# Transformer layers with latent attention, product-key experts and gated mixing

A Trainium2 kernel in Tile, and a series of changes to it. Each change is traced through the code, then its result is given.

The kernel queues its large products as steps in `strm`: `GStep` for plain gemms, `UStep` and `VStep` for the two expert matrices. `prep` loads weights through `raw` tiles and splits them into high and low parts in `wh` and `wl`, and `mm` issues three TensorE products per pair into PSUM banks tagged "acc" or "ms". Side work such as top-k, gates and transposes sits in generators that `bg` advances between steps, paid from a cost budget. `xt` holds the transposed activations, and `PT` holds expert gates and activations, its last rows being lent first to `pq2` and `skT`. Tile derives the waits from reads and writes in code order and gives each tile a slot of its tag at its first write.

## The inputs

The reference program's inputs, by name, type and shape:

~~~text
x: float32 [1, 256, 2048]
p: float32 [1, 1, 256, 256]
positions: int32 [1, 256]
mix_norm_gain: float32 [1, 2048]
w_in: float32 [1, 2048, 2112]
w_pool: float32 [1, 4, 256, 256]
pool_scale: float32 [1, 1024]
q_lat_gain: float32 [1, 512]
kv_lat_gain: float32 [1, 512]
w_uq: float32 [1, 512, 1536]
w_ukv: float32 [1, 512, 2048]
q_norm_gain: float32 [1, 192]
k_norm_gain: float32 [1, 192]
w_out: float32 [1, 2048, 2048]
ffn_norm_gain: float32 [1, 2048]
w_pq: float32 [1, 2048, 2048]
sub_k1: float32 [1, 8, 128, 128]
sub_k2: float32 [1, 8, 128, 128]
expert_u: float32 [1, 16384, 2048]
expert_v: float32 [1, 16384, 2048]
ple_norm_gain: float32 [1, 2048]
w_ple_gate: float32 [1, 2048, 2048]
w_ple_proj: float32 [1, 256, 2048]
norm_g_2: float32 [1, 2048]
w_in_2: float32 [1, 2048, 11264]
q_norm_g_2: float32 [1, 128]
k_norm_g_2: float32 [1, 128]
sgu_norm_g_2: float32 [1, 128]
w_spatial_2: float32 [1, 8, 128, 128]
b_spatial_2: float32 [1, 8, 128]
w_proj_a_2: float32 [1, 1024, 2048]
w_proj_b_2: float32 [1, 1024, 2048]
w_out_2: float32 [1, 2048, 2048]
~~~

## The kernel

This version passes the check below. Parts that the changes do not touch are left out, as marked.

~~~python
import math
from contextlib import ExitStack
import numpy as np
import concourse.bass as bass
import concourse.tile as tile
from concourse import mybir
from concourse._compat import with_exitstack
from concourse.masks import make_identity
F32 = mybir.dt.float32
F32R = mybir.dt.float32r
BF16 = mybir.dt.bfloat16
I32 = mybir.dt.int32
U32 = mybir.dt.uint32
AF = mybir.ActivationFunctionType
OP = mybir.AluOpType
AX = mybir.AxisListType.X
EPS = 1e-6
GC1 = math.sqrt(2.0 / math.pi)
GC3 = GC1 * 0.044715
NEG = -3.0e38
FH = 64
class Background:
    def __init__(self):
        self.gens, self.credit = [], 0.0
    def add(self, g):
        self.gens.append(g)
    def one(self):
        if not self.gens:
            return 0.0
        try:
            c = next(self.gens[0])
            return 1.0 if c is None else c
        except StopIteration:
            self.gens.pop(0)
            return 0.0
    def run(self, budget):
        self.credit = min(self.credit, 0.0) + budget
        while self.credit > 0 and self.gens:
            self.credit -= self.one()
    def drain(self):
        while self.gens:
            self.one()
        self.credit = 0.0
class Stream:
    def __init__(self):
        self.steps, self.ip, self.im = [], 0, 0
    def prep(self):
        while self.ip < len(self.steps) and self.ip <= self.im + self.steps[self.ip].la:
            self.steps[self.ip].prep()
            self.ip += 1
    def adv(self, n, bg=None, budget=1.0):
        for _ in range(n):
            self.prep()
            self.steps[self.im].mm()
            self.im += 1
            if bg is not None:
                bg.run(budget)
def pipelined(stages, n, cost):
    for i in range(n + len(stages) - 1):
        for s in reversed(range(len(stages))):
            if 0 <= i - s < n:
                stages[s](i - s)
        yield cost
@with_exitstack
def tile_kernel(ctx: ExitStack, tc: tile.TileContext, A, out, dbg=None):
    nc = tc.nc
    V, S, T, G, SP = nc.vector, nc.scalar, nc.tensor, nc.gpsimd, nc.sync
    PS = bass.MemoryType.PSUM
    dbg = dbg or {}
    const = ctx.enter_context(tc.tile_pool(name="const", bufs=1))
    wp = ctx.enter_context(tc.tile_pool(name="wp", bufs=1))
    xp = ctx.enter_context(tc.tile_pool(name="xp", bufs=1))
    psp = ctx.enter_context(tc.tile_pool(name="psp", bufs=4, space=PS))
    ctx.enter_context(tc.manual_schedule())
    def raw_tile():
        return wp.tile([128, 2048], F32, tag="raw", name="raw", bufs=3)
    def wh_tile():
        return wp.tile([128, 512], F32R, tag="wh", name="wh", bufs=8)
    def wl_tile():
        return wp.tile([128, 512], F32R, tag="wl", name="wl", bufs=8)
    def bank(tag):
        return psp.tile([128, 512], F32, tag=tag, name=tag)
    def dump(name, ap):
        if name in dbg:
            SP.dma_start(dbg[name], ap)
    def split(hi, lo, src):
        S.activation(hi, src, AF.Copy)
        V.tensor_tensor(lo, src, hi.bitcast(F32), op=OP.subtract)
    def split_scaled(hi, lo, src, col):
        S.activation(hi, src, AF.Copy, scale=col)
        V.scalar_tensor_tensor(lo, src, col, hi.bitcast(F32), op0=OP.mult, op1=OP.subtract)
    def rsqrt(y, m, n):
        ti = const.tile([128, 16], I32, tag="rs_i", name="rs_i", bufs=2)
        b = const.tile([128, 16], F32, tag="rs_b", name="rs_b", bufs=2)
# ... lines 95 to 101 left out
    def rms_r(y, ssq, n, inv):
        m = const.tile([128, 16], F32, tag="rs_m", name="rs_m", bufs=2)[:, :n]
        V.tensor_scalar(m, ssq, inv, EPS, op0=OP.mult, op1=OP.add)
        rsqrt(y, m, n)
    h = const.tile([128, 2, 2048], F32, name="h")
    ident = const.tile([128, 128], F32, name="ident")
    make_identity(nc, ident)
    gc = const.tile([128, 92], F32, name="gc")
    gst = const.tile([16, 128], F32, name="gst")
# ... lines 111 to 118 left out
    def gains_gen():
        g2t = const.tile([76, 128], F32, name="gst2")
        r0 = 0
        for name, ap, n in (
            ("ffn", A["ffn_norm_gain"][0].rearrange("(k p) -> k p", p=128), 16),
            ("ple", A["ple_norm_gain"][0].rearrange("(k p) -> k p", p=128), 16),
            ("n2", A["norm_g_2"][0].rearrange("(k p) -> k p", p=128), 16),
            ("pool", A["pool_scale"][0].rearrange("(k p) -> k p", p=128), 8),
            ("qlat", A["q_lat_gain"][0].rearrange("(k p) -> k p", p=128), 4),
# ... lines 128 to 137 left out
        for _ in range(6):
            yield 1.5
        pt = bank("ms")
        T.transpose(pt[:, :76], g2t, ident[:76, :76])
        S.activation(gc[:, 16:92], pt[:, :76], AF.Copy)
        yield 0.3
    def gcol(name, k=0):
        return gc[:, cols[name] + k:cols[name] + k + 1]
    def bcast(ap, n):
        return bass.AP(tensor=ap.tensor, offset=ap.offset, ap=[[0, 128], [1, n]])
    junk = const.tile([128, 512], BF16, name="junk")
    strm = Stream()
    bg = Background()
    class GStep:
        def __init__(self, g, k):
            self.g, self.k = g, k
            self.la = 2 if len(g.chunks) < 3 else 1
        def prep(self):
            g, k = self.g, self.k
            if k % g.kper == 0:
                n = min(g.kper, g.nk - k)
                raw = raw_tile()[:, :n * g.ncols].rearrange("p (k c) -> p k c", k=n)
                src = g.W[(g.k0 + k) * 128:(g.k0 + k + n) * 128, g.col0:g.col0 + g.ncols]
                SP.dma_start(raw, src.rearrange("(k p) c -> p k c", p=128))
                g.raw = raw
            raw = g.raw[:, k % g.kper, :]
            self.w = []
            for c0, sz in g.chunks:
                hi, lo = wh_tile()[:, :sz], wl_tile()[:, :sz]
                split(hi, lo, raw[:, c0:c0 + sz])
                self.w.append((hi, lo))
        def mm(self):
            g, k = self.g, self.k
            if k == 0:
                g.acc = [[bank(g.tags[c]) for c in range(len(g.chunks))] for tb in range(2)]
            first, last = k == 0, k == g.nk - 1
            for tb in range(2):
                xh, xl = g.lhs(k, tb)
                for c, (c0, sz) in enumerate(g.chunks):
                    hi, lo = self.w[c]
                    o = g.acc[tb][c][:, :sz]
                    T.matmul(o, xh, hi, start=first, stop=False)
                    T.matmul(o, xh, lo, start=False, stop=False)
# ... lines 181 to 189 left out
    C1024 = [(0, 512), (512, 512)]
    def gemm(W, nk, col0, chunks, lhs, evac, k0=0, kper=2, tags=("acc", "acc", "ms"), after=None):
        g = Group()
        g.W, g.nk, g.col0, g.chunks, g.lhs, g.evac, g.k0, g.kper, g.tags, g.after = (
            W, nk, col0, chunks, lhs, evac, k0, kper, tags, after)
        g.ncols = sum(s for _, s in chunks)
        for k in range(nk):
            strm.steps.append(GStep(g, k))
    xt = {}
    def new_xt():
        xt["h"] = xp.tile([128, 16, 256], F32R, tag="xh", name="xh")
        xt["l"] = xp.tile([128, 16, 256], F32R, tag="xl", name="xl")
    def lhs_pair(hi, lo):
        return lambda k, tb: (hi()[:, k, tb * 128:(tb + 1) * 128], lo()[:, k, tb * 128:(tb + 1) * 128])
    lhs_x = lhs_pair(lambda: xt["h"], lambda: xt["l"])
    def transposed(src, col, hi, lo, j, n=2):
# ... lines 206 to 211 left out
        for kk in range(n):
            k = n * j + kk
            split_scaled(hi[:, k, :], lo[:, k, :], pt[:, kk * 256:(kk + 1) * 256], col(k))
    def xt_gen(gname, j0, j1):
        for j in range(j0, j1):
            transposed(h, lambda k: gcol(gname, k), xt["h"], xt["l"], j)
            yield
    def flat(t):
        return t.rearrange("p a b -> p (a b)")
    def small(name, n):
        return const.tile([128, n], F32, name=name)
    ssp = {n: const.tile([128, 2, 4], F32, name=f"ss_{n}") for n in ("mix", "ffn", "ple", "n2")}
    rr = {n: small(f"r_{n}", 2) for n in ("mix", "ffn", "ple", "n2")}
    def square_part(name, tb, c0):
        S.activation(junk, h[:, tb, c0:c0 + 512], AF.Square, accum_out=ssp[name][:, tb, c0 // 512:c0 // 512 + 1])
    def finish_r(name):
        ss = const.tile([128, 2], F32, tag="ss2", name="ss2", bufs=2)
        V.tensor_reduce(ss, ssp[name], AX, OP.add)
        rms_r(rr[name], ss, 2, 1.0 / 2048)
    p1 = ExitStack()
    mx = p1.enter_context(tc.tile_pool(name="mx", bufs=1))
    def m8(shape, dt=F32, name="m8"):
        return mx.tile(shape, dt, tag="m8", name=name, bufs=7)
    lat = m8([128, 2, 1024], name="lat")
    krope = mx.tile([128, 2, 64], F32, name="krope")
    xpool = m8([128, 2, 1024], name="xpool")
    band = m8([128, 4, 384], name="band")
    r_lat = mx.tile([128, 4], F32, name="r_lat")
    L = {}
    tabs = {n: mx.tile([128, 2, 64], F32, name=n) for n in ("qc", "qs", "kc", "ks")}
    def ev_lat(tb, c0, sz, ps):
        r = rr["mix"][:, tb:tb + 1]
        n = min(sz, 1024 - c0)
        S.activation(lat[:, tb, c0:c0 + n], ps[:, :n], AF.Copy, scale=r)
        if n < sz:
            S.activation(krope[:, tb], ps[:, n:sz], AF.Copy, scale=r)
    def ev_pool(tb, c0, sz, ps):
        S.activation(xpool[:, tb, c0:c0 + sz], ps, AF.Copy, scale=rr["mix"][:, tb:tb + 1])
    def ev_q(i):
        def f(tb, c0, sz, ps):
            S.activation(L["q"][tb].rearrange("p h d -> p (h d)")[:, 768 * i + c0:768 * i + c0 + sz], ps, AF.Copy,
                         scale=r_lat[:, tb:tb + 1])
        return f
    def ev_kv(base):
        def f(tb, c0, sz, ps):
            S.activation(L["kv"][:, tb].rearrange("p h d -> p (h d)")[:, base + c0:base + c0 + sz], ps, AF.Copy,
                         scale=r_lat[:, 2 + tb:3 + tb])
        return f
    def ev_h(base, ss=None):
        def f(tb, c0, sz, ps):
            d = h[:, tb, base + c0:base + c0 + sz]
            V.tensor_tensor(d, ps, d, op=OP.add)
            if ss:
                square_part(ss, tb, base + c0)
        return f
    gemm(A["w_in"][0], 16, 1024, [(0, 384), (384, 352), (736, 352)], lhs_x, ev_lat, kper=1)
    C512 = [(0, 512)]
    def ev_pool_at(base):
        return lambda tb, c0, sz, ps: ev_pool(tb, base + c0, sz, ps)
    gemm(A["w_in"][0], 16, 0, C512, lhs_x, ev_pool_at(0), kper=4)
# ... lines 272 to 289 left out
    def setup_gen():
        rg = mx.tile([128, 2, 64], F32, name="rg")
        G.dma_start(rg[:, 0], bcast(A["q_norm_gain"][0, 128:192], 64))
        G.dma_start(rg[:, 1], bcast(A["k_norm_gain"][0, 128:192], 64))
        posi = mx.tile([128, 2], I32, name="posi")
        G.dma_start(posi, A["positions"][0].rearrange("(b p) -> p b", p=128))
        inv = mx.tile([128, 32], F32, name="inv")
# ... lines 297 to 319 left out
        posf = mx.tile([128, 2], F32, name="posf")
        V.tensor_copy(posf, posi)
        ang = mx.tile([128, 2, 32], F32, name="ang")
# ... lines 323 to 325 left out
        MAGIC = 12582912.0
# ... lines 327 to 329 left out
        trig = mx.tile([128, 2, 2, 32], F32, name="trig")
        kk = mx.tile([128, 2, 32], F32, name="kk")
# ... lines 332 to 353 left out
    def mixstat_gen():
        for c in range(4):
            for tb in range(2):
                square_part("mix", tb, c * 512)
                yield 0.5
        finish_r("mix")
        yield 1.5
# ... lines 361 to 370 left out
    ssl = mx.tile([128, 6], F32, name="ssl")
# ... lines 372 to 396 left out
    L["kv"] = mx.tile([128, 2, 8, 256], F32, name="kv")
    def pool_gen():
        dT = xp.tile([128, 8, 256], F32, tag="xh", name="dT")
        wpool = L["wpool"]
        yp = xp.tile([128, 2, 8, 256], F32R, tag="xl", name="yp")
# ... lines 402 to 423 left out
    qkr = {n: mx.tile([128, 4, 256], F32, name=n) for n in ("qTr", "kTr")}
    rqk = {n: mx.tile([128, 2, 8], F32, name=n) for n in ("rq", "rk")}
    ssh = mx.tile([128, 2, 8], F32, name="ssh")
    sqp = mx.tile([128, 8, 64], F32, name="sqp")
    def sumsq(src, n):
        for tb in range(2):
            for hd in range(8):
                S.activation(junk[:, :n], src[tb][:, hd, 0:n], AF.Square, accum_out=ssh[:, tb, hd:hd + 1])
            yield 0.5
    def rotate(dst, x, ct, st, tmp):
        n = x.shape[1]
        cb = ct[:, None, :].to_broadcast([128, n, 64])
        sb = st[:, None, :].to_broadcast([128, n, 64])
        V.tensor_tensor(dst, x, cb, op=OP.mult)
        V.tensor_tensor(tmp, x, sb, op=OP.mult)
        V.tensor_tensor(dst[:, :, 0:32], dst[:, :, 0:32], tmp[:, :, 32:64], op=OP.subtract)
        V.tensor_tensor(dst[:, :, 32:64], dst[:, :, 32:64], tmp[:, :, 0:32], op=OP.add)
    def nope_T(dst, src, colname, hd):
        pt = bank("ms")
        for i in range(2):
            for tb in range(2):
                T.transpose(pt[:, i * 256 + tb * 128:i * 256 + (tb + 1) * 128], src[tb][:, hd + i, 0:128], ident)
        S.activation(dst[:, hd:hd + 2, :].rearrange("p a b -> p (a b)"), pt, AF.Copy, scale=gcol(colname))
    def rope_T(dst, rot, j):
        pt = bank("ms")
        for i in range(2):
            for tb in range(2):
                T.transpose(pt[:, i * 256 + tb * 128:i * 256 + (tb + 1) * 128],
                            rot[:, tb, 4 * j + 2 * i:4 * j + 2 * i + 2, :].rearrange("p a b -> p (a b)"), ident)
        V.tensor_copy(dst[:, 2 * j:2 * j + 2, :].rearrange("p a b -> p (a b)"), pt)
# ... lines 454 to 472 left out
    krot = mx.tile([128, 2, 64], F32, name="krot")
# ... lines 474 to 500 left out
    mask1 = mx.tile([128, 256], F32, name="mask1")
    G.memset(mask1, 0.0)
    G.memset(mask1[0:64, 192:256], -1e30)
    def softmax(pool, s, ps, rcol, mask, n):
        V.scalar_tensor_tensor(s[:, :n], ps, rcol, mask[:, 256 - n:256], op0=OP.mult, op1=OP.add)
        nm = pool.tile([128, 2], F32, tag="nm", name="nm", bufs=6)
        V.tensor_reduce(nm[:, 0:1], s[:, :n], AX, OP.max, negate=True)
        return nm
    def softmax2(s, nm, n):
        S.activation(s[:, :n], s[:, :n], AF.Exp, bias=nm[:, 0:1], accum_out=nm[:, 1:2])
        V.reciprocal(nm[:, 1:2], nm[:, 1:2])
        S.activation(s[:, :n], s[:, :n], AF.Copy, scale=nm[:, 1:2])
    def probs_T(pool, s0, s1):
        pt = bank("ms")
        T.transpose(pt[:, 0:128], s0[:, 0:128], ident)
        T.transpose(pt[:, 128:256], s1[:, 0:128], ident)
        T.transpose(pt[:, 256:384], s1[:, 128:256], ident)
        pT = pool.tile([128, 384], F32, tag="pT", name="pT", bufs=2)
        S.activation(pT, pt[:, 0:384], AF.Copy)
        return pT
    odone = [0]
    def att_gen():
        rq, kv = rqk["rq"], L["kv"]
        sv, nv, pv = {}, {}, {}
        def scores(hd):
# ... lines 526 to 533 left out
            sv[hd] = [mx.tile([128, 256], F32, tag=f"s{tb}", name=f"s{tb}", bufs=3) for tb in range(2)]
            nv[hd] = [softmax(mx, sv[hd][tb], ps[:, tb * 256:tb * 256 + 128 * (tb + 1)], rq[:, tb, hd:hd + 1], mask1,
                              128 * (tb + 1)) for tb in range(2)]
        def exps(hd):
            for tb in range(2):
                softmax2(sv[hd][tb], nv[hd][tb], 128 * (tb + 1))
        def probs(hd):
            pv[hd] = probs_T(mx, *sv[hd])
        def outs(hd):
            po = bank("ms")
            T.matmul(po[:, 0:256], kv[:, 0, hd, 128:256], pv[hd][:, 0:256], start=True, stop=False)
            T.matmul(po[:, 128:256], kv[:, 1, hd, 128:256], pv[hd][:, 256:384], start=False, stop=True)
            split(ot["h"][:, hd, :], ot["l"][:, hd, :], po[:, 0:256])
            odone[0] = hd + 1
# ... lines 548 to 583 left out
    tk = p2.enter_context(tc.tile_pool(name="tk", bufs=1))
    big = p2.enter_context(tc.tile_pool(name="big", bufs=1))
    PT = big.tile([128, FH, 256], F32, name="PT")
    pq2 = [PT[:, FH - 24 + 8 * i:FH - 16 + 8 * i, :].rearrange("p a b -> p (a b)").rearrange("p (b c) -> p b c", b=2)
           for i in range(2)]
    skT = PT[:, FH - 8:FH, :].rearrange("p a b -> p (a b)").rearrange("p (s n) -> p s n", s=16)
    def t1(dt, name):
        return tk.tile([128, 256], dt, tag="t1", name=name, bufs=5)
    def g2(shape, dt=F32, name="g2"):
        return tk.tile(shape, dt, tag="g2", name=name, bufs=5)
    iota = tk.tile([128, 16], F32, name="iota")
    G.iota(iota, pattern=[[1, 16]], base=0, channel_multiplier=0, allow_small_or_imprecise_dtypes=True)
    r_bc = tk.tile([128, 256], F32, name="r_bc")
    iota8 = tk.tile([128, 128, 8], BF16, name="iota8")
    G.iota(iota8, pattern=[[1, 128], [0, 8]], base=0, channel_multiplier=0, allow_small_or_imprecise_dtypes=True)
    eT = tk.tile([128, 2, 256], BF16, name="eT")
    gT = tk.tile([128, 3, 256], BF16, name="gT")
    vsel2 = [tk.tile([128, 8, 16], F32, name=f"vsel{s}") for s in range(2)]
    i122 = [[tk.tile([128, 8, 16], F32, name=f"i{s}{b}") for s in range(2)] for b in range(2)]
    csel2 = [tk.tile([128, 8, 16], U32, name=f"csel{s}") for s in range(2)]
    esel = [tk.tile([128, 128], F32, name=f"e{s}") for s in range(2)]
    gsel = tk.tile([128, 128], F32, name="gsel")
    PP = {}
    def ev_pq(i):
        def f(tb, c0, sz, ps):
            S.activation(pq2[i][:, tb, c0:c0 + sz], ps, AF.Copy, scale=rr["ffn"][:, tb:tb + 1])
        return f
    for i in range(2):
        gemm(A["w_pq"][0], 16, 1024 * i, C1024, lhs_x, ev_pq(i))
    state = {"fdone": 0, "tdone": 0}
    class UStep:
        def __init__(self, half, f):
            self.half, self.f = half, f
            self.la = 0 if half and not f else 1
        def prep(self):
            e = (self.half * FH + self.f) * 128
            raw = raw_tile()[:, 0:2048]
            SP.dma_start(raw, A["expert_u"][0, e:e + 128, :])
            self.u = []
            for q in range(4):
                pt = bank("ms")
                for i in range(4):
                    k = 4 * q + i
                    T.transpose(pt[:, i * 128:(i + 1) * 128], raw[:, k * 128:(k + 1) * 128], ident)
                hi, lo = wh_tile(), wl_tile()
                split(hi, lo, pt)
                self.u.append((hi, lo))
        def mm(self):
            acc = bank("acc")[:, 0:256]
            for k in range(16):
                hi, lo = self.u[k // 4]
                c = slice((k % 4) * 128, (k % 4 + 1) * 128)
                T.matmul(acc, hi[:, c], xt["h"][:, k, :], start=(k == 0), stop=False)
                T.matmul(acc, hi[:, c], xt["l"][:, k, :], start=False, stop=False)
                T.matmul(acc, lo[:, c], xt["h"][:, k, :], start=False, stop=(k == 15))
            u_finish()
            a = t1(F32, "ga")
            S.activation(a, acc, AF.Square)
            S.activation(a, a, AF.Copy, scale=GC3, bias=GC1)
            V.tensor_tensor(a, a, acc, op=OP.mult)
            pend.append((self.f, acc, a))
    pend = []
    def u_finish():
        if not pend:
            return
        f, x, a = pend.pop()
        S.activation(a, a, AF.Tanh)
        td = state["tdone"]
        if td:
            V.scalar_tensor_tensor(a[:, :td], a[:, :td], 1.0, x[:, :td], op0=OP.add, op1=OP.mult)
            V.tensor_tensor(PT[:, f, :td], a[:, :td], PT[:, f, :td], op=OP.mult)
        if td < 256:
            V.scalar_tensor_tensor(PT[:, f, td:], a[:, td:], 1.0, x[:, td:], op0=OP.add, op1=OP.mult)
        state["fdone"] = f + 1
    class VStep:
        la = 1
        acc = None
        def __init__(self, half, f):
            self.half, self.f = half, f
        def prep(self):
            e = (self.half * FH + self.f) * 128
            raw = raw_tile()[:, 0:2048]
            SP.dma_start(raw, A["expert_v"][0, e:e + 128, :])
            ph = t1(F32R, "ph")
            pl = t1(F32R, "pl")
            split(ph, pl, PT[:, self.f, :])
            self.p = (ph, pl)
            self.w = []
            for c in range(4):
                hi, lo = wh_tile(), wl_tile()
                split(hi, lo, raw[:, c * 512:(c + 1) * 512])
                self.w.append((hi, lo))
        def mm(self):
            first, last = self.f == 0, self.f == FH - 1
            if first:
                VStep.acc = [[bank("acc" if tb == 0 else "ms") for c in range(4)] for tb in range(2)]
            ph, pl = self.p
            for tb in range(2):
                t = slice(tb * 128, (tb + 1) * 128)
                for c in range(4):
                    o = VStep.acc[tb][c]
                    T.matmul(o, ph[:, t], self.w[c][0], start=first, stop=False)
                    T.matmul(o, ph[:, t], self.w[c][1], start=False, stop=False)
                    T.matmul(o, pl[:, t], self.w[c][0], start=False, stop=last)
            if last:
                for tb in range(2):
                    for c in range(4):
                        d = h[:, tb, c * 512:(c + 1) * 512]
                        V.tensor_tensor(d, VStep.acc[tb][c], d, op=OP.add)
                        if self.half == 1:
                            square_part("ple", tb, c * 512)
    for half in range(2):
        for f in range(FH):
            strm.steps.append(UStep(half, f))
        for f in range(FH):
            strm.steps.append(VStep(half, f))
    def sk_gen():
        sk = raw_tile().rearrange("p (a b) -> p a b", a=16)
        S.dma_start(sk[:, 0:8], A["sub_k1"][0].rearrange("h n d -> n h d"))
        S.dma_start(sk[:, 8:16], A["sub_k2"][0].rearrange("h n d -> n h d"))
        yield
        yield
        yield
        yield
        for j in range(4):
            pt = bank("ms")
            for i in range(4):
                T.transpose(pt[:, i * 128:(i + 1) * 128], sk[:, 4 * j + i, :], ident)
            V.tensor_copy(skT[:, 4 * j:4 * j + 4, :].rearrange("p a b -> p (a b)"), pt)
            yield
        pt = bank("ms")
        for tb in range(2):
            T.transpose(pt[:, tb * 128:(tb + 1) * 128], rr["ffn"][:, tb:tb + 1].to_broadcast([128, 128]), ident)
        V.tensor_copy(r_bc, pt[:, 0:256])
        yield
    def p_gen():
        pin = g2([128, 2, 256], name="pin")
        S.dma_start(pin, A["p"][0, 0].rearrange("(b p) c -> p b c", p=128))
        PP["h"] = g2([128, 2, 256], F32R, "pph")
        PP["l"] = g2([128, 2, 256], F32R, "ppl")
        yield
        yield
        yield
        pt = bank("ms")
        for kk in range(2):
            for tb in range(2):
                T.transpose(pt[:, kk * 256 + tb * 128:kk * 256 + (tb + 1) * 128],
                            pin[:, tb, kk * 128:(kk + 1) * 128], ident)
        split(flat(PP["h"]), flat(PP["l"]), pt)
        yield
    def scores_gen(grp):
        for h2 in range(2):
            qT = []
            for i in range(2):
                hd = 2 * h2 + i
                pt = bank("ms")
                for side in range(2):
                    for tb in range(2):
                        c0 = hd * 256 + side * 128
                        T.transpose(pt[:, side * 256 + tb * 128:side * 256 + (tb + 1) * 128],
                                    pq2[grp][:, tb, c0:c0 + 128], ident)
                t = g2([128, 2, 256], name="qT")
                S.activation(t.rearrange("p a b -> p (a b)"), pt, AF.Copy)
                qT.append(t)
                yield 0.5
            for tb in range(2):
                ps = bank("ms")
                for i in range(2):
                    for side in range(2):
                        T.matmul(ps[:, (2 * i + side) * 128:(2 * i + side + 1) * 128],
                                 qT[i][:, side, tb * 128:(tb + 1) * 128],
                                 skT[:, side * 8 + 4 * grp + 2 * h2 + i, :], start=True, stop=True)
                s = g2([128, 4, 128], name="sc")
                S.activation(s.rearrange("p a b -> p (a b)"), ps, AF.Copy)
                yield 0.5
                yield from topk_pair(tb, 4 * grp + 2 * h2, s)
    def top16(vals, idx, src, n):
        tmp = g2([128, 256], name="mr")[:, :n]
        V.max(vals[:, 0:8], src)
        V.max_index(idx[:, 0:8], vals[:, 0:8], src)
        V.match_replace(tmp, vals[:, 0:8], src, NEG)
        V.max(vals[:, 8:16], tmp)
        V.max_index(idx[:, 8:16], vals[:, 8:16], tmp)
    def topk_pair(tb, h0, s):
        vsel, i12, csel = vsel2[tb], i122[tb], csel2[tb]
        for i in range(2):
            hd = h0 + i
            v12 = tk.tile([128, 2, 16], F32, tag="v12", name="v12", bufs=2)
            ix = tk.tile([128, 2, 16], U32, tag="ix", name="ix", bufs=2)
            for side in range(2):
                top16(v12[:, side], ix[:, side], s[:, 2 * i + side, :], 128)
                S.activation(i12[side][:, hd, :], ix[:, side], AF.Copy)
            yield 2.1
            cand = g2([128, 16, 16], name="cand")
            V.tensor_tensor(cand, v12[:, 0][:, :, None].to_broadcast([128, 16, 16]),
                            v12[:, 1][:, None, :].to_broadcast([128, 16, 16]), op=OP.add)
            top16(vsel[:, hd], csel[:, hd], cand.rearrange("p a b -> p (a b)"), 256)
            yield 2.1
    def topk_gen(tb):
        vsel, i12, csel = vsel2[tb], i122[tb], csel2[tb]
        ci = csel.rearrange("p a b -> p (a b)")
        rc = tk.tile([128, 128], U32, tag="rc", name="rc", bufs=2)
        rf = tk.tile([128, 8, 16], F32, tag="rf", name="rf", bufs=2)
        for side in range(2):
            if side == 0:
                V.tensor_scalar(rc, ci, 4, None, op0=OP.logical_shift_right)
            else:
                V.tensor_scalar(rc, ci, 15, None, op0=OP.bitwise_and)
            V.tensor_copy(rf.rearrange("p a b -> p (a b)"), rc)
            for h2 in range(4):
                oh = g2([128, 2, 16, 16], name="oh")
                hs = slice(2 * h2, 2 * h2 + 2)
                V.tensor_tensor(oh, rf[:, hs][:, :, :, None].to_broadcast([128, 2, 16, 16]),
                                iota[:, None, None, :].to_broadcast([128, 2, 16, 16]), op=OP.is_equal)
                V.tensor_tensor(oh, oh, i12[side][:, hs][:, :, None, :].to_broadcast([128, 2, 16, 16]), op=OP.mult)
                V.tensor_reduce(esel[side][:, 32 * h2:32 * h2 + 32].rearrange("p (a b) -> p a b", a=2), oh, AX, OP.add)
                yield 1.9
        g3 = gsel.rearrange("p (a b) -> p a b", a=8)
        V.tensor_tensor(g3, vsel, vsel[:, :, 0:1].to_broadcast([128, 8, 16]), op=OP.subtract)
        S.activation(gsel, gsel, AF.Exp)
        sm = tk.tile([128, 8], F32, tag="sm", name="sm", bufs=2)
        V.tensor_reduce(sm, g3, AX, OP.add)
        V.reciprocal(sm, sm)
        V.scalar_tensor_tensor(g3, g3, 0.5, sm[:, :, None].to_broadcast([128, 8, 16]), op0=OP.mult, op1=OP.mult)
        yield
        pt = bank("ms")
        for i, src in enumerate((esel[0], esel[1], gsel)):
            T.transpose(pt[:, i * 128:(i + 1) * 128], src, ident)
        tt = slice(tb * 128, (tb + 1) * 128)
        S.activation(eT[:, :, tt], pt[:, 0:256].rearrange("p (a b) -> p a b", a=2), AF.Copy)
        S.activation(gT[:, 0, tt], pt[:, 256:384], AF.Copy)
        rest = t1(F32, "rest")
        V.tensor_tensor(rest[:, 0:128], pt[:, 256:384], gT[:, 0, tt], op=OP.subtract)
        V.tensor_copy(gT[:, 1, tt], rest[:, 0:128])
        V.tensor_tensor(gT[:, 2, tt], rest[:, 0:128], gT[:, 1, tt], op=OP.subtract)
        dump(f"e1_{tb}", esel[0])
        dump(f"e2_{tb}", esel[1])
        dump(f"g_{tb}", gsel)
        yield
    def gate_gen(half):
        if half:
            V.tensor_scalar(eT[:, 0, :], eT[:, 0, :], -float(FH), None, op0=OP.add)
        def one_hots(b):
            t = slice(8 * b, 8 * b + 8)
            o2 = g2([128, 128, 8], BF16, "o2")
            o1 = tk.tile([128, FH, 8], BF16, tag="o1", name="o1", bufs=1)
            o3 = tk.tile([128, 3, FH, 8], BF16, tag="o3", name="o3", bufs=2)
            V.tensor_tensor(o2, iota8, eT[:, 1:2, t].to_broadcast([128, 128, 8]), op=OP.is_equal)
            V.tensor_tensor(o1, iota8[:, 0:FH], eT[:, 0:1, t].to_broadcast([128, FH, 8]), op=OP.is_equal)
            V.tensor_tensor(o3, o1[:, None].to_broadcast([128, 3, FH, 8]),
                            gT[:, :, None, t].to_broadcast([128, 3, FH, 8]), op=OP.mult)
            return o2, o3
        def products(oh):
            acc = bank("acc")
            o2, o3 = oh
            for j in range(8):
                for i in range(3):
                    T.matmul(acc[:, j * FH:(j + 1) * FH], o2[:, :, j], o3[:, i, :, j], start=(i == 0), stop=(i == 2))
            return acc
        def place(b, acc):
            fd = state["fdone"]
            av = acc.rearrange("p (t f) -> p f t", f=FH)
            tt = slice(8 * b, 8 * b + 8)
            if fd:
                V.tensor_tensor(PT[:, 0:fd, tt], av[:, 0:fd], PT[:, 0:fd, tt], op=OP.mult)
            if fd < FH:
                S.activation(PT[:, fd:FH, tt], av[:, fd:FH], AF.Copy)
            state["tdone"] = 8 * b + 8
        oh = one_hots(0)
        acc = None
        yield
        for b in range(32):
            if acc is not None:
                place(b - 1, acc)
            acc = products(oh)
            if b < 31:
                oh = one_hots(b + 1)
            yield 3.2
        place(31, acc)
        yield
    def xs_gen():
        for k in range(16):
            x = t1(F32, "xs")
            V.tensor_tensor(x, xt["h"][:, k, :].bitcast(F32), xt["l"][:, k, :].bitcast(F32), op=OP.add)
            V.tensor_tensor(x, x, r_bc, op=OP.mult)
            split(xt["h"][:, k, :], xt["l"][:, k, :], x)
            yield 1.0
    for _ in range(3):
        bg.one()
        strm.adv(1)
    bg.add(sk_gen())
    strm.adv(13, bg, 2)
    bg.drain()
    bg.add(scores_gen(0))
    xs = Background()
    xs.add(xs_gen())
    for k in range(16):
        strm.adv(1, bg, 0.7)
        xs.one()
    bg.add(scores_gen(1))
    bg.add(topk_gen(0))
    bg.add(topk_gen(1))
    bg.add(gate_gen(0))
    strm.adv(FH - 1, bg, 3.3)
    bg.drain()
    strm.adv(1)
    u_finish()
    strm.adv(FH)
    state.update(fdone=0, tdone=0)
    bg.add(gate_gen(1))
    bg.add(p_gen())
    strm.adv(FH - 1, bg, 3.3)
    bg.drain()
    strm.adv(1)
    u_finish()
    pp = None
    def ev_pp(tb, c0, sz, ps):
        S.activation(pp[:, tb, c0:c0 + sz], ps, AF.Copy, scale=0.5)
    def ev_gate(base):
        def f(tb, c0, sz, ps):
            t = g2([128, 512], name="gt")
            S.activation(t, ps, AF.Tanh, scale=rhalf[:, tb:tb + 1])
            V.scalar_tensor_tensor(t, t, 1.0, pp[:, tb, c0:c0 + sz], op0=OP.add, op1=OP.mult)
            d = h[:, tb, base + c0:base + c0 + sz]
            V.tensor_tensor(d, d, t, op=OP.add)
            square_part("n2", tb, base + c0)
        return f
    rhalf = small("rhalf", 2)
    lhs_pp = lhs_pair(lambda: PP["h"], lambda: PP["l"])
    for i in range(2):
        gemm(A["w_ple_proj"][0], 2, 1024 * i, C1024, lhs_pp, ev_pp)
        gemm(A["w_ple_gate"][0], 16, 1024 * i, C1024, lhs_x, ev_gate(1024 * i))
    strm.adv(FH)
    dump("h2", h)
    if "stop2" in dbg:
        return
    pp = PT[:, 0:8, :].rearrange("p a b -> p (a b)").rearrange("p (b c) -> p b c", b=2)
    strm.adv(2)
    finish_r("ple")
    V.tensor_scalar(rhalf, rr["ple"], 0.5, None, op0=OP.mult)
    new_xt()
    bg.add(xt_gen("ple", 0, 8))
    bg.one()
    bg.one()
    strm.adv(16, bg)
    bg.drain()
    strm.adv(2)
    x_old = dict(xt)
    xn2 = {}
    strm.adv(16)
    p2.close()
    dump("h3", h)
    new_xt()
    bg.add(xt_gen("n2", 0, 8))
    bg.one()
    bg.one()
    finish_r("n2")
    p3 = ExitStack()
    b8 = p3.enter_context(tc.tile_pool(name="b8", bufs=1))
    r2 = rr["n2"]
    r2h = small("r2h", 2)
    V.tensor_scalar(r2h, r2, 0.5, None, op0=OP.mult)
    def t8(dt=F32):
        return b8.tile([128, 2048], dt, tag="b8", name="b8", bufs=9)
    B = {}
    def nat(n):
        return B[n].rearrange("p (b c) -> p b c", b=2)
    def get(n, tb):
        return B[n].rearrange("p (b h d) -> p b h d", b=2, d=128)[:, tb]
    def ev_plain(n):
        def f(tb, c0, sz, ps):
            if n not in B:
                B[n] = t8()
            S.activation(nat(n)[:, tb, c0:c0 + sz], ps, AF.Copy, scale=r2[:, tb:tb + 1])
        return f
    def ev_tanh(n):
        def f(tb, c0, sz, ps):
            if n not in B:
                B[n] = t8()
            S.activation(nat(n)[:, tb, c0:c0 + sz], ps, AF.Tanh, scale=r2h[:, tb:tb + 1])
        return f
    def gelu_gen(n):
        for tb in range(2):
            for c in range(2):
                x = nat(n)[:, tb, c * 512:(c + 1) * 512]
                a = b8.tile([128, 512], F32, tag="ga2", name="ga2", bufs=3)
# ... lines 970 to 976 left out
    def silu_gen(n):
        for tb in range(2):
            for c in range(2):
                x = nat(n)[:, tb, c * 512:(c + 1) * 512]
                a = b8.tile([128, 512], F32, tag="ga2", name="ga2", bufs=3)
                S.activation(a, x, AF.Tanh, scale=0.5)
                V.scalar_tensor_tensor(x, a, 1.0, x, op0=OP.add, op1=OP.mult)
                yield
    ss8 = b8.tile([128, 2, 8], F32, name="ss8")
    rq2 = b8.tile([128, 2, 8], F32, name="rq2")
    rk2 = b8.tile([128, 2, 8], F32, name="rk2")
    rv2 = b8.tile([128, 2, 8], F32, name="rv2")
    def head_ss(n):
        for tb in range(2):
            for c in range(2):
                a = b8.tile([128, 512], F32, tag="ga2", name="ga2", bufs=3)
                S.activation(a, nat(n)[:, tb, c * 512:(c + 1) * 512], AF.Square)
                V.tensor_reduce(ss8[:, tb, 4 * c:4 * c + 4], a.rearrange("p (h d) -> p h d", d=128), AX, OP.add)
    def qstat_gen():
        head_ss("q")
        yield
        rms_r(flat(rq2), flat(ss8), 16, 1.0 / 128)
        V.tensor_scalar(flat(rq2), flat(rq2), 128 ** -0.5, None, op0=OP.mult)
        yield
    def kstat_gen():
        head_ss("k")
        yield
        rms_r(flat(rk2), flat(ss8), 16, 1.0 / 128)
        yield
        for tb in range(2):
            V.tensor_tensor(get("k", tb), get("k", tb), rk2[:, tb][:, :, None].to_broadcast([128, 8, 128]), op=OP.mult)
            yield
    mask2 = b8.tile([128, 256], F32, name="mask2")
# ... lines 1010 to 1012 left out
    sgain = b8.tile([128, 128], F32, name="sgain")
    wsT = b8.tile([128, 8, 128], F32, name="wsT")
    def ws_gen():
        S.dma_start(sgain, bcast(A["sgu_norm_g_2"][0], 128))
        w = b8.tile([128, 8, 128], F32, name="wsn")
        S.dma_start(w, A["w_spatial_2"][0].rearrange("g t s -> t g s"))
        yield
        yield
        yield
        for j in range(2):
            pt = bank("ms")
            for i in range(4):
                T.transpose(pt[:, i * 128:(i + 1) * 128], w[:, 4 * j + i, :], ident)
            d = wsT[:, 4 * j:4 * j + 4, :]
            V.tensor_copy(flat(d), pt)
            G.affine_select(d, d, pattern=[[0, 4], [1, 128]], compare_op=OP.is_ge, fill=0.0, base=0,
                            channel_multiplier=-1)
            yield
    def att2_gen():
        B["att"] = t8()
        for hd in range(8):
# ... lines 1034 to 1037 left out
            qk = b8.tile([128, 2, 256], F32, tag="qk", name="qk", bufs=2)
# ... lines 1039 to 1046 left out
            s = [b8.tile([128, 256], F32, tag=f"s{tb}", name=f"s{tb}", bufs=2) for tb in range(2)]
# ... lines 1048 to 1062 left out
    TT = {}
    def to_T(n, src, scale):
        TT[n + "h"], TT[n + "l"] = t8(F32R), t8(F32R)
        hi, lo = (TT[n + x].rearrange("p (k t) -> p k t", k=8) for x in "hl")
# ... lines 1067 to 1078 left out
    def ya_gen():
        for tb in range(2):
            V.tensor_tensor(nat("att")[:, tb], nat("att")[:, tb], nat("za")[:, tb], op=OP.mult)
            yield
        dump("att", nat("att"))
        yield from to_T("a", "att", 0.5)
# ... lines 1085 to 1112 left out
    def on(*gens):
        def f():
            for g in gens:
                bg.add(g())
        return f
# ... lines 1118 to 1130 left out
    ):
        gemm(W2, 16, 1024 * i, C1024, lhs_x, ev(n), after=after)
    def ev_ya(i):
        def f(tb, c0, sz, ps):
            d = nat(f"ga{i}")[:, tb, c0:c0 + sz]
            V.scalar_tensor_tensor(d, d, 1.0, ps, op0=OP.add, op1=OP.mult)
        return f
    def ev_yb(i):
        def f(tb, c0, sz, ps):
            d = nat(f"gb{i}")[:, tb, c0:c0 + sz]
            a = nat(f"ga{i}")[:, tb, c0:c0 + sz]
            V.scalar_tensor_tensor(d, d, 1.0, ps, op0=OP.add, op1=OP.mult)
            V.tensor_tensor(a, a, d, op=OP.add)
        return f
    def pair_T(n):
        return lhs_pair(lambda: TT[n + "h"].rearrange("p (k t) -> p k t", k=8),
                        lambda: TT[n + "l"].rearrange("p (k t) -> p k t", k=8))
    for i in range(2):
        gemm(A["w_proj_a_2"][0], 8, 1024 * i, C1024, pair_T("a"), ev_ya(i))
        gemm(A["w_proj_b_2"][0], 8, 1024 * i, C1024, pair_T("b"), ev_yb(i))
    def ev_out(base):
        def f(tb, c0, sz, ps):
            d = h[:, tb, base + c0:base + c0 + sz]
            V.scalar_tensor_tensor(d, ps, 0.5, d, op0=OP.mult, op1=OP.add)
            SP.dma_start(out[0, tb * 128:(tb + 1) * 128, base + c0:base + c0 + sz], d)
        return f
    for i in range(2):
        gemm(A["w_out_2"][0], 16, 1024 * i, C1024, lhs_x, ev_out(1024 * i))
    strm.adv(8, bg)
    bg.drain()
    bg.add(ws_gen())
    strm.adv(8, bg)
    strm.adv(16 * 10, bg, 1)
    bg.drain()
    if "att" in dbg:
        dump("q2", nat("ga0"))
    mt = {}
    def merged_gen(i, j0, j1):
        for j in range(j0, j1):
            pt = bank("ms")
            for kk in range(2):
                for tb in range(2):
                    k = 2 * j + kk
                    T.transpose(pt[:, kk * 256 + tb * 128:kk * 256 + (tb + 1) * 128],
                                nat(f"ga{i}")[:, tb, k * 128:(k + 1) * 128], ident)
            k0 = 8 * i + 2 * j
            split(flat(xt["h"][:, k0:k0 + 2, :]), flat(xt["l"][:, k0:k0 + 2, :]), pt)
            yield
    strm.adv(16)
    new_xt()
    bg.add(merged_gen(0, 0, 4))
    strm.adv(8, bg)
    bg.drain()
    strm.adv(8)
    bg.add(merged_gen(1, 0, 4))
    bg.run(1)
    strm.adv(8, bg)
    bg.drain()
    strm.adv(24)
    p3.close()
_INS = ['x', 'p', 'positions', 'mix_norm_gain', 'w_in', 'w_pool', 'pool_scale', 'q_lat_gain', 'kv_lat_gain', 'w_uq',
        'w_ukv', 'q_norm_gain', 'k_norm_gain', 'w_out', 'ffn_norm_gain', 'w_pq', 'sub_k1', 'sub_k2', 'expert_u',
        'expert_v', 'ple_norm_gain', 'w_ple_gate', 'w_ple_proj', 'norm_g_2', 'w_in_2', 'q_norm_g_2', 'k_norm_g_2',
        'sgu_norm_g_2', 'w_spatial_2', 'b_spatial_2', 'w_proj_a_2', 'w_proj_b_2', 'w_out_2']
_OUT = (1, 256, 2048)
def kernel(**inputs):
# ... lines 1197 to 1200 left out
    for name in _INS:
        a = np.ascontiguousarray(inputs[name])
        arrays[f"in_{name}_dram"] = a
        aps[name] = nc.dram_tensor(f"in_{name}_dram", a.shape, mybir.dt.from_np(a.dtype), kind="ExternalInput").ap()
    out = nc.dram_tensor("out_0_dram", _OUT, F32, kind="ExternalOutput").ap()
# ... lines 1206 to 1210 left out
~~~

## The check

Each version is built for the chip and then run in the instruction-level simulator with its race detector on. The run must end, and the outputs must be finite and agree with the reference within bounds. A version can fail by a data race (a PSUM bank conflict among them), a semaphore race, a deadlock, NaN or inf, wrong values, a read of memory that it has not written, or a refusal by the build. The simulator fills memory that was never written with NaN and refuses most reads of bytes that still belong to an earlier tile. Tile gives a tile its slot at its first write; tiles of one tag take their slots in the order in which the code first writes them, while other ready work may be reordered; a deadlock over slots is found when the kernel is built.

## Change 1, to the kernel above

~~~diff
--- before.py
+++ after.py
@@ -868,18 +868,25 @@
             V.tensor_tensor(x, x, r_bc, op=OP.mult)
             split(xt["h"][:, k, :], xt["l"][:, k, :], x)
             yield 1.0
-    for _ in range(3):
+    strm.adv(2)
+    for _ in range(4):
         bg.one()
         strm.adv(1)
     bg.add(sk_gen())
-    strm.adv(13, bg, 2)
-    bg.drain()
-    bg.add(scores_gen(0))
     xs = Background()
     xs.add(xs_gen())
-    for k in range(16):
-        strm.adv(1, bg, 0.7)
+    for k in range(6, 16):
+        bg.one()
+        if k >= 8:
+            xs.one()
+        strm.adv(1)
+    bg.drain()
+    bg.add(scores_gen(0))
+    for k in range(8):
         xs.one()
+        strm.adv(1, bg, 0.5)
+    strm.adv(8, bg, 1.3)
+    state["bank"] = "acc"
     bg.add(scores_gen(1))
     bg.add(topk_gen(0))
     bg.add(topk_gen(1))
@@ -892,7 +899,7 @@
     state.update(fdone=0, tdone=0)
     bg.add(gate_gen(1))
     bg.add(p_gen())
-    strm.adv(FH - 1, bg, 3.3)
+    strm.adv(FH - 1, bg, 1.6)
     bg.drain()
     strm.adv(1)
     u_finish()
~~~

The change starts xs_gen during the first w_pq gemm instead of alongside the second, reorders the surrounding background calls, sets an extra state entry and lowers a pacing budget. Two things are to be checked: whether sk_gen has written r_bc before xs_gen first reads it, and whether the values in pq2[1] carry the rr["ffn"] factor exactly once.

In `sk_gen` four bare `yield` lines follow the two `S.dma_start` loads, each of the four `skT` passes yields once, and only then comes `V.tensor_copy(r_bc, pt[:, 0:256])`. r_bc is therefore written in the ninth `next()`. The new loop calls `bg.one()` once per trip from k = 6, so even with nothing queued ahead the ninth call falls at k = 14.

`xs.one()` begins at k = 8, when sk_gen has had three calls at most. There xs_gen issues `V.tensor_tensor(x, x, r_bc, op=OP.mult)`. No dependency can put a read behind a write that the code issues later, so VectorE reads SBUF bytes that r_bc has never owned.

The first gemm ends after 2 + 4 + 10 = 16 steps. Columns 0 to 7 are scaled at k = 8 to 15, and column 8 + k before step k of the second gemm, so that gemm reads scaled columns only. `ev_pq` still applies `scale=rr["ffn"][:, tb:tb + 1]`, which squares the factor. That second fault would show only in compared outputs; the unwritten read stops the run before them.

Verdict: it reads memory that it has not written, or goes out of bounds.

Result: the version read memory that it had not written, or went out of bounds.

~~~text
RuntimeError: Attempt to read data for sbuf tensor r_bc_2859 (id: 523) accessed memory that's potentially conflicting with
  - otl_1807 (line 234, id: 342)
~~~

## Change 2, to the kernel above

~~~diff
--- before.py
+++ after.py
@@ -851,14 +851,14 @@
             state["tdone"] = 8 * b + 8
         oh = one_hots(0)
         acc = None
-        yield
+        yield 4.0
         for b in range(32):
             if acc is not None:
                 place(b - 1, acc)
             acc = products(oh)
             if b < 31:
                 oh = one_hots(b + 1)
-            yield 3.2
+            yield 2.6
         place(31, acc)
         yield
     def xs_gen():
~~~

The change alters only the costs that gate_gen yields, so that its batches are spread differently over the UStep stream. Two things are to be checked: whether place and u_finish, through fdone and tdone, still combine each PT element's gate and activation exactly once, and whether the four "acc" banks suffice when two gate batches fall between consecutive UStep accumulators.

`place` tests `fd = state["fdone"]`: rows below fd already hold an activation and are multiplied by the gate, rows from fd on receive the gate by copy. `u_finish` tests `td = state["tdone"]`: columns below td hold a gate and are multiplied, the others receive the activation. For element (f, t), whichever of `place(t // 8)` and `u_finish(f)` the code issues first stores, and the other multiplies. Both counters advance in that code order, so the yielded costs do not enter. `bg.drain()` makes sure that tdone is 256 before rows 62 and 63 are finished.

A budget of 3.3 less 2.6 leaves 0.7, so a second batch can follow one UStep. In each batch `place(b - 1, acc)` reads the old bank before `products(oh)` writes a new one, so one gate bank is pending. A UStep bank stays pending until the next `mm` calls `u_finish()`, after that `mm` has written its own. The peak is one gate bank plus two UStep banks, three of four. No first write waits for a release issued after it.

Verdict: it passes the check.

Result: the version passed the check.

## Change 3, on top of change 2

~~~diff
--- before.py
+++ after.py
@@ -46,6 +46,8 @@
         self.steps, self.ip, self.im = [], 0, 0
     def prep(self):
         while self.ip < len(self.steps) and self.ip <= self.im + self.steps[self.ip].la:
+            if sum(s.nw for s in self.steps[self.im:self.ip + 1]) > 8:
+                break
             self.steps[self.ip].prep()
             self.ip += 1
     def adv(self, n, bg=None, budget=1.0):
@@ -151,7 +153,8 @@
     class GStep:
         def __init__(self, g, k):
             self.g, self.k = g, k
-            self.la = 2 if len(g.chunks) < 3 else 1
+            self.la = 3
+            self.nw = len(g.chunks)
         def prep(self):
             g, k = self.g, self.k
             if k % g.kper == 0:
@@ -606,12 +609,16 @@
     PP = {}
     def ev_pq(i):
         def f(tb, c0, sz, ps):
-            S.activation(pq2[i][:, tb, c0:c0 + sz], ps, AF.Copy, scale=rr["ffn"][:, tb:tb + 1])
+            if i:
+                S.activation(pq2[i][:, tb, c0:c0 + sz], ps, AF.Copy)
+            else:
+                S.activation(pq2[i][:, tb, c0:c0 + sz], ps, AF.Copy, scale=rr["ffn"][:, tb:tb + 1])
         return f
     for i in range(2):
         gemm(A["w_pq"][0], 16, 1024 * i, C1024, lhs_x, ev_pq(i))
-    state = {"fdone": 0, "tdone": 0}
+    state = {"fdone": 0, "tdone": 0, "bank": "ms"}
     class UStep:
+        nw = 4
         def __init__(self, half, f):
             self.half, self.f = half, f
             self.la = 0 if half and not f else 1
@@ -657,6 +664,7 @@
         state["fdone"] = f + 1
     class VStep:
         la = 1
+        nw = 4
         acc = None
         def __init__(self, half, f):
             self.half, self.f = half, f
@@ -701,6 +709,10 @@
         sk = raw_tile().rearrange("p (a b) -> p a b", a=16)
         S.dma_start(sk[:, 0:8], A["sub_k1"][0].rearrange("h n d -> n h d"))
         S.dma_start(sk[:, 8:16], A["sub_k2"][0].rearrange("h n d -> n h d"))
+        pt = bank("ms")
+        for tb in range(2):
+            T.transpose(pt[:, tb * 128:(tb + 1) * 128], rr["ffn"][:, tb:tb + 1].to_broadcast([128, 128]), ident)
+        V.tensor_copy(r_bc, pt[:, 0:256])
         yield
         yield
         yield
@@ -711,11 +723,6 @@
                 T.transpose(pt[:, i * 128:(i + 1) * 128], sk[:, 4 * j + i, :], ident)
             V.tensor_copy(skT[:, 4 * j:4 * j + 4, :].rearrange("p a b -> p (a b)"), pt)
             yield
-        pt = bank("ms")
-        for tb in range(2):
-            T.transpose(pt[:, tb * 128:(tb + 1) * 128], rr["ffn"][:, tb:tb + 1].to_broadcast([128, 128]), ident)
-        V.tensor_copy(r_bc, pt[:, 0:256])
-        yield
     def p_gen():
         pin = g2([128, 2, 256], name="pin")
         S.dma_start(pin, A["p"][0, 0].rearrange("(b p) c -> p b c", p=128))
@@ -736,7 +743,7 @@
             qT = []
             for i in range(2):
                 hd = 2 * h2 + i
-                pt = bank("ms")
+                pt = bank(state["bank"])
                 for side in range(2):
                     for tb in range(2):
                         c0 = hd * 256 + side * 128
@@ -747,7 +754,7 @@
                 qT.append(t)
                 yield 0.5
             for tb in range(2):
-                ps = bank("ms")
+                ps = bank(state["bank"])
                 for i in range(2):
                     for side in range(2):
                         T.matmul(ps[:, (2 * i + side) * 128:(2 * i + side + 1) * 128],
@@ -805,8 +812,8 @@
         V.tensor_reduce(sm, g3, AX, OP.add)
         V.reciprocal(sm, sm)
         V.scalar_tensor_tensor(g3, g3, 0.5, sm[:, :, None].to_broadcast([128, 8, 16]), op0=OP.mult, op1=OP.mult)
-        yield
-        pt = bank("ms")
+        yield 4.0
+        pt = bank(state["bank"])
         for i, src in enumerate((esel[0], esel[1], gsel)):
             T.transpose(pt[:, i * 128:(i + 1) * 128], src, ident)
         tt = slice(tb * 128, (tb + 1) * 128)
@@ -897,13 +904,15 @@
     strm.adv(1)
     u_finish()
     pp = None
-    def ev_pp(tb, c0, sz, ps):
-        S.activation(pp[:, tb, c0:c0 + sz], ps, AF.Copy, scale=0.5)
+    def ev_pp(base):
+        def f(tb, c0, sz, ps):
+            S.activation(pp[:, tb, base + c0:base + c0 + sz], ps, AF.Copy, scale=0.5)
+        return f
     def ev_gate(base):
         def f(tb, c0, sz, ps):
             t = g2([128, 512], name="gt")
             S.activation(t, ps, AF.Tanh, scale=rhalf[:, tb:tb + 1])
-            V.scalar_tensor_tensor(t, t, 1.0, pp[:, tb, c0:c0 + sz], op0=OP.add, op1=OP.mult)
+            V.scalar_tensor_tensor(t, t, 1.0, pp[:, tb, base + c0:base + c0 + sz], op0=OP.add, op1=OP.mult)
             d = h[:, tb, base + c0:base + c0 + sz]
             V.tensor_tensor(d, d, t, op=OP.add)
             square_part("n2", tb, base + c0)
@@ -911,32 +920,33 @@
     rhalf = small("rhalf", 2)
     lhs_pp = lhs_pair(lambda: PP["h"], lambda: PP["l"])
     for i in range(2):
-        gemm(A["w_ple_proj"][0], 2, 1024 * i, C1024, lhs_pp, ev_pp)
+        gemm(A["w_ple_proj"][0], 2, 1024 * i, C1024, lhs_pp, ev_pp(1024 * i))
+    for i in range(2):
         gemm(A["w_ple_gate"][0], 16, 1024 * i, C1024, lhs_x, ev_gate(1024 * i))
     strm.adv(FH)
     dump("h2", h)
     if "stop2" in dbg:
         return
-    pp = PT[:, 0:8, :].rearrange("p a b -> p (a b)").rearrange("p (b c) -> p b c", b=2)
+    pp = PT[:, 0:16, :].rearrange("p a b -> p (a b)").rearrange("p (b c) -> p b c", b=2)
     strm.adv(2)
     finish_r("ple")
     V.tensor_scalar(rhalf, rr["ple"], 0.5, None, op0=OP.mult)
     new_xt()
     bg.add(xt_gen("ple", 0, 8))
     bg.one()
+    strm.adv(1)
     bg.one()
+    strm.adv(1)
     strm.adv(16, bg)
     bg.drain()
-    strm.adv(2)
-    x_old = dict(xt)
-    xn2 = {}
-    strm.adv(16)
+    bg.add(xt_gen("n2", 0, 8))
+    strm.adv(1)
+    for j in range(4):
+        strm.adv(2)
+        bg.one()
+    strm.adv(7)
     p2.close()
     dump("h3", h)
-    new_xt()
-    bg.add(xt_gen("n2", 0, 8))
-    bg.one()
-    bg.one()
     finish_r("n2")
     p3 = ExitStack()
     b8 = p3.enter_context(tc.tile_pool(name="b8", bufs=1))
@@ -1156,10 +1166,13 @@
         return f
     for i in range(2):
         gemm(A["w_out_2"][0], 16, 1024 * i, C1024, lhs_x, ev_out(1024 * i))
-    strm.adv(8, bg)
+    strm.adv(2)
+    for j in range(4):
+        bg.one()
+        strm.adv(1)
     bg.drain()
     bg.add(ws_gen())
-    strm.adv(8, bg)
+    strm.adv(10, bg)
     strm.adv(16 * 10, bg, 1)
     bg.drain()
     if "att" in dbg:
@@ -1179,12 +1192,13 @@
     strm.adv(16)
     new_xt()
     bg.add(merged_gen(0, 0, 4))
-    strm.adv(8, bg)
+    strm.adv(2)
+    strm.adv(6, bg)
     bg.drain()
     strm.adv(8)
     bg.add(merged_gen(1, 0, 4))
-    bg.run(1)
-    strm.adv(8, bg)
+    strm.adv(2)
+    strm.adv(6, bg)
     bg.drain()
     strm.adv(24)
     p3.close()
~~~

The change deepens GStep look-ahead under a tile-count limit, drops the scale from the second ev_pq, moves the r_bc computation earlier, and regroups the ple, n2 and merged phases. Two things are to be checked: whether pq2[1] still receives rr["ffn"] exactly once, and whether xt_gen("n2") overwrites xt columns only after the last w_ple_gate step that reads them.

`ev_pq(1)` is now a plain `AF.Copy`, so rr["ffn"] can reach pq2[1] only through xt. The main loop is that of the version it starts from: 3 + 13 steps finish the first gemm, and each of the next 16 trips runs `strm.adv(1, bg, 0.7)` and then `xs.one()`. Step k of the second gemm reads column k through `lhs_x`; xs_gen multiplies that column by r_bc only afterwards, and Tile keeps the write behind the read. All 16 columns are read unscaled, so pq2[1] carries the factor zero times.

`scores_gen(1)` turns those values into heads 4 to 7. A positive per-token factor leaves the top-16 order alone, but `S.activation(gsel, gsel, AF.Exp)` then exponentiates unscaled differences, so half of the eight heads get wrong gates.

In the second w_ple_gate gemm, `strm.adv(1)` and pass j's `strm.adv(2)` have issued steps 0 to 2j + 2 when `bg.one()` overwrites columns 2j and 2j + 1. The last seven steps precede the overwrite of columns 8 to 15. That place holds, and the output is wrong through the first.

Verdict: it gives wrong values.

Result: the version gave wrong values.

~~~text
output 0 (1, 256, 2048): relative error 3.644e-01 (under 2e-2 is asked for); farthest at (0, 125, 1216): 241.14657592773438 for -1317.5523681640625
~~~

## Change 4, on top of change 2

~~~diff
--- before.py
+++ after.py
@@ -151,7 +151,7 @@
     class GStep:
         def __init__(self, g, k):
             self.g, self.k = g, k
-            self.la = 2 if len(g.chunks) < 3 else 1
+            self.la = 3 if len(g.chunks) < 3 else 1
         def prep(self):
             g, k = self.g, self.k
             if k % g.kper == 0:
@@ -606,7 +606,10 @@
     PP = {}
     def ev_pq(i):
         def f(tb, c0, sz, ps):
-            S.activation(pq2[i][:, tb, c0:c0 + sz], ps, AF.Copy, scale=rr["ffn"][:, tb:tb + 1])
+            if i:
+                S.activation(pq2[i][:, tb, c0:c0 + sz], ps, AF.Copy)
+            else:
+                S.activation(pq2[i][:, tb, c0:c0 + sz], ps, AF.Copy, scale=rr["ffn"][:, tb:tb + 1])
         return f
     for i in range(2):
         gemm(A["w_pq"][0], 16, 1024 * i, C1024, lhs_x, ev_pq(i))
@@ -701,6 +704,10 @@
         sk = raw_tile().rearrange("p (a b) -> p a b", a=16)
         S.dma_start(sk[:, 0:8], A["sub_k1"][0].rearrange("h n d -> n h d"))
         S.dma_start(sk[:, 8:16], A["sub_k2"][0].rearrange("h n d -> n h d"))
+        pt = bank("ms")
+        for tb in range(2):
+            T.transpose(pt[:, tb * 128:(tb + 1) * 128], rr["ffn"][:, tb:tb + 1].to_broadcast([128, 128]), ident)
+        V.tensor_copy(r_bc, pt[:, 0:256])
         yield
         yield
         yield
@@ -711,11 +718,6 @@
                 T.transpose(pt[:, i * 128:(i + 1) * 128], sk[:, 4 * j + i, :], ident)
             V.tensor_copy(skT[:, 4 * j:4 * j + 4, :].rearrange("p a b -> p (a b)"), pt)
             yield
-        pt = bank("ms")
-        for tb in range(2):
-            T.transpose(pt[:, tb * 128:(tb + 1) * 128], rr["ffn"][:, tb:tb + 1].to_broadcast([128, 128]), ident)
-        V.tensor_copy(r_bc, pt[:, 0:256])
-        yield
     def p_gen():
         pin = g2([128, 2, 256], name="pin")
         S.dma_start(pin, A["p"][0, 0].rearrange("(b p) c -> p b c", p=128))
@@ -736,7 +738,7 @@
             qT = []
             for i in range(2):
                 hd = 2 * h2 + i
-                pt = bank("ms")
+                pt = bank("acc")
                 for side in range(2):
                     for tb in range(2):
                         c0 = hd * 256 + side * 128
@@ -747,7 +749,7 @@
                 qT.append(t)
                 yield 0.5
             for tb in range(2):
-                ps = bank("ms")
+                ps = bank("acc")
                 for i in range(2):
                     for side in range(2):
                         T.matmul(ps[:, (2 * i + side) * 128:(2 * i + side + 1) * 128],
@@ -805,8 +807,8 @@
         V.tensor_reduce(sm, g3, AX, OP.add)
         V.reciprocal(sm, sm)
         V.scalar_tensor_tensor(g3, g3, 0.5, sm[:, :, None].to_broadcast([128, 8, 16]), op0=OP.mult, op1=OP.mult)
-        yield
-        pt = bank("ms")
+        yield 4.0
+        pt = bank("acc")
         for i, src in enumerate((esel[0], esel[1], gsel)):
             T.transpose(pt[:, i * 128:(i + 1) * 128], src, ident)
         tt = slice(tb * 128, (tb + 1) * 128)
@@ -868,18 +870,24 @@
             V.tensor_tensor(x, x, r_bc, op=OP.mult)
             split(xt["h"][:, k, :], xt["l"][:, k, :], x)
             yield 1.0
-    for _ in range(3):
+    strm.adv(2)
+    for _ in range(4):
         bg.one()
         strm.adv(1)
     bg.add(sk_gen())
-    strm.adv(13, bg, 2)
-    bg.drain()
-    bg.add(scores_gen(0))
     xs = Background()
     xs.add(xs_gen())
-    for k in range(16):
-        strm.adv(1, bg, 0.7)
+    for k in range(6, 16):
+        bg.one()
+        if k >= 8:
+            xs.one()
+        strm.adv(1)
+    bg.drain()
+    bg.add(scores_gen(0))
+    for k in range(8):
         xs.one()
+        strm.adv(1, bg, 0.5)
+    strm.adv(8, bg, 1.3)
     bg.add(scores_gen(1))
     bg.add(topk_gen(0))
     bg.add(topk_gen(1))
@@ -892,18 +900,20 @@
     state.update(fdone=0, tdone=0)
     bg.add(gate_gen(1))
     bg.add(p_gen())
-    strm.adv(FH - 1, bg, 3.3)
+    strm.adv(FH - 1, bg, 1.6)
     bg.drain()
     strm.adv(1)
     u_finish()
     pp = None
-    def ev_pp(tb, c0, sz, ps):
-        S.activation(pp[:, tb, c0:c0 + sz], ps, AF.Copy, scale=0.5)
+    def ev_pp(base):
+        def f(tb, c0, sz, ps):
+            S.activation(pp[:, tb, base + c0:base + c0 + sz], ps, AF.Copy, scale=0.5)
+        return f
     def ev_gate(base):
         def f(tb, c0, sz, ps):
             t = g2([128, 512], name="gt")
             S.activation(t, ps, AF.Tanh, scale=rhalf[:, tb:tb + 1])
-            V.scalar_tensor_tensor(t, t, 1.0, pp[:, tb, c0:c0 + sz], op0=OP.add, op1=OP.mult)
+            V.scalar_tensor_tensor(t, t, 1.0, pp[:, tb, base + c0:base + c0 + sz], op0=OP.add, op1=OP.mult)
             d = h[:, tb, base + c0:base + c0 + sz]
             V.tensor_tensor(d, d, t, op=OP.add)
             square_part("n2", tb, base + c0)
@@ -911,32 +921,33 @@
     rhalf = small("rhalf", 2)
     lhs_pp = lhs_pair(lambda: PP["h"], lambda: PP["l"])
     for i in range(2):
-        gemm(A["w_ple_proj"][0], 2, 1024 * i, C1024, lhs_pp, ev_pp)
+        gemm(A["w_ple_proj"][0], 2, 1024 * i, C1024, lhs_pp, ev_pp(1024 * i))
+    for i in range(2):
         gemm(A["w_ple_gate"][0], 16, 1024 * i, C1024, lhs_x, ev_gate(1024 * i))
     strm.adv(FH)
     dump("h2", h)
     if "stop2" in dbg:
         return
-    pp = PT[:, 0:8, :].rearrange("p a b -> p (a b)").rearrange("p (b c) -> p b c", b=2)
+    pp = PT[:, 0:16, :].rearrange("p a b -> p (a b)").rearrange("p (b c) -> p b c", b=2)
     strm.adv(2)
     finish_r("ple")
     V.tensor_scalar(rhalf, rr["ple"], 0.5, None, op0=OP.mult)
     new_xt()
     bg.add(xt_gen("ple", 0, 8))
     bg.one()
+    strm.adv(1)
     bg.one()
+    strm.adv(1)
     strm.adv(16, bg)
     bg.drain()
-    strm.adv(2)
-    x_old = dict(xt)
-    xn2 = {}
-    strm.adv(16)
+    bg.add(xt_gen("n2", 0, 8))
+    strm.adv(1)
+    for j in range(4):
+        strm.adv(2)
+        bg.one()
+    strm.adv(7)
     p2.close()
     dump("h3", h)
-    new_xt()
-    bg.add(xt_gen("n2", 0, 8))
-    bg.one()
-    bg.one()
     finish_r("n2")
     p3 = ExitStack()
     b8 = p3.enter_context(tc.tile_pool(name="b8", bufs=1))
@@ -1156,10 +1167,13 @@
         return f
     for i in range(2):
         gemm(A["w_out_2"][0], 16, 1024 * i, C1024, lhs_x, ev_out(1024 * i))
-    strm.adv(8, bg)
+    strm.adv(2)
+    for j in range(4):
+        bg.one()
+        strm.adv(1)
     bg.drain()
     bg.add(ws_gen())
-    strm.adv(8, bg)
+    strm.adv(10, bg)
     strm.adv(16 * 10, bg, 1)
     bg.drain()
     if "att" in dbg:
@@ -1179,12 +1193,13 @@
     strm.adv(16)
     new_xt()
     bg.add(merged_gen(0, 0, 4))
-    strm.adv(8, bg)
+    strm.adv(2)
+    strm.adv(6, bg)
     bg.drain()
     strm.adv(8)
     bg.add(merged_gen(1, 0, 4))
-    bg.run(1)
-    strm.adv(8, bg)
+    strm.adv(2)
+    strm.adv(6, bg)
     bg.drain()
     strm.adv(24)
     p3.close()
~~~

The change deepens look-ahead for groups of fewer than three chunks, scales each xt column before the second w_pq gemm reads it, moves top-k PSUM tiles to "acc", and regroups later phases. Two things are to be checked: whether each xt column is scaled once, between its reads by the two w_pq gemms, and whether scores_gen(0) can obtain "acc" banks while the second gemm accumulates.

The first gemm's steps run as 2 + 4 + 10 = 16. At k = 8 to 15 xs_gen scales columns 0 to 7, each already read by an earlier step. Column 8 + k is scaled after that gemm and before step k of the second. With `ev_pq(1)` a plain copy, the factor enters pq2[1] once.

`C1024` has two chunks, both tagged "acc", and `g.acc` opens them for two values of tb: 2 × 2 = 4 banks, all that `bufs=4` gives. Step 0 of the second gemm writes all four, and they stay held until `ev_pq(1)` reads the sums of step 15. In that first trip `strm.adv(1, bg, 0.5)` then starts `scores_gen(0)`, whose `pt = bank("acc")` asks for a fifth.

The kernel enters `tc.manual_schedule()`, which leaves the order to the code, so these transposes stand on TensorE before the matmuls of steps 1 to 15. The Trainium skill's TensorE page says that a transpose is a matmul and that matmuls start in program order. The transpose waits for a bank, the bank for step 15, and step 15 for the transpose. ScalarE's copy of `pt` waits too, with later weight splits behind it, so `raw` slots also fill.

Verdict: it deadlocks.

Result: the version deadlocked.

~~~text
DeadlockException: Deadlock detected!
Tile acc_3383 (needed by I-3384, InstMatmult from kernel.py::745) is waiting for a slot of tag 'acc' (without tag= or offset=, a tile's tag is its name) of pool 'psp' (bufs=4); all of that tag's slots are held by acc_3367, acc_3368, acc_3369, acc_3370.
Tile raw_3581 (needed by I-3582, InstDMACopy from kernel.py::161) is waiting for a slot of tag 'raw' (without tag= or offset=, a tile's tag is its name) of pool 'wp' (bufs=3); all of that tag's slots are held by raw_3395, raw_3461, raw_3529.
If the tiles on a line above must be live at the same time, raise bufs= for their tag or give some of them another tag.
  line 1221, in kernel: with tile.TileContext(nc) as tc:
~~~
